# A change to a kernel

A Trainium2 kernel in Tile. Each change is traced through the code before it is run; then its result is given, and at the end why.

## The inputs

From the reference program:

~~~python
D_MODEL = 1024
BATCH = 1
SEQ = 256
DEPTH = 1
CHUNK = 64
N_META = 16
D_MIX = D_MODEL
ATT_W = D_MIX // 2
ATT_HEADS = 4
HEAD_DIM = ATT_W // (2 * ATT_HEADS)
ATT_Q = ATT_HEADS * 2 * HEAD_DIM
ATT_V = ATT_HEADS * 2 * HEAD_DIM
SSM_W = D_MIX - ATT_W
SSM_CG = 16
SSM_G = SSM_W // SSM_CG
SSM_N = 64
IN_COLS = 2 * ATT_Q + ATT_V + SSM_W
N_BUCKETS = 32
MAX_DISTANCE = 128
Q_BLOCK = 128
N_EXPERTS = 32
TOP_K = 4
D_FF = D_MODEL
SWIGLU_LIMIT = 7.0
SWIGLU_ALPHA = 1.702
MOE_BLOCK = 256
LN_EPS = 1e-5
NEG_INF = -1e30
DEEPNORM_ALPHA = (2.0 * DEPTH) ** 0.25
DEEPNORM_BETA = (8.0 * DEPTH) ** -0.25
kernel_name = "hymba_diffattn_s5_moe_deepnorm"
~~~

The reference program's inputs, by name, type and shape:

~~~text
x: float32 [1, 256, 1024]
meta_tokens: float32 [16, 1024]
ln_in_g: float32 [1024]
ln_in_b: float32 [1024]
rel_bias: float32 [32, 4]
w_in: float32 [1, 1024, 2048]
lambda_q1: float32 [1, 64]
lambda_k1: float32 [1, 64]
lambda_q2: float32 [1, 64]
lambda_k2: float32 [1, 64]
subln_g: float32 [1, 128]
a_re: float32 [1, 32, 64]
a_im: float32 [1, 32, 64]
log_step: float32 [1, 32]
b_re: float32 [1, 32, 64, 16]
b_im: float32 [1, 32, 64, 16]
c_re: float32 [1, 32, 16, 64]
c_im: float32 [1, 32, 16, 64]
d_skip: float32 [1, 512]
w_glu: float32 [1, 512, 512]
b_glu: float32 [1, 512]
w_out: float32 [1, 1024, 1024]
ln1_g: float32 [1, 1024]
ln1_b: float32 [1, 1024]
w_router: float32 [1, 1024, 32]
b_router: float32 [1, 32]
w_gate: float32 [1, 32, 1024, 1024]
b_gate: float32 [1, 32, 1024]
w_up: float32 [1, 32, 1024, 1024]
b_up: float32 [1, 32, 1024]
w_down: float32 [1, 32, 1024, 1024]
b_down: float32 [1, 32, 1024]
ln2_g: float32 [1, 1024]
ln2_b: float32 [1, 1024]
~~~

## The kernel

This version passes the check below. Parts that the changes do not touch are left out, as marked.

~~~python
import math
from contextlib import ExitStack
import numpy as np
import concourse.bass as bass
import concourse.tile as tile
from concourse import mybir
from concourse.bass import ds
from concourse._compat import with_exitstack
F32 = mybir.dt.float32
BF = mybir.dt.bfloat16
FR = mybir.dt.float32r
I32 = mybir.dt.int32
AF = mybir.ActivationFunctionType
OP = mybir.AluOpType
AX = mybir.AxisListType
PSUM = bass.MemoryType.PSUM
DRAM = bass.MemoryType.DRAM
D = 1024
NT = 256
NM = 16
NP = NT + NM
NE = 32
ALPHA = 2.0 ** 0.25
EPS = 1e-5
NB = 399
GROUPS = [[("f0", 64), ("f1", 64)], [(6, 64), (28, 32), (27, 32)], [(1, 128)], [(7, 64), (26, 32), (25, 32)],
          [(2, 128)], [(8, 64), (24, 32), (23, 32)], [(0, 128)], [(0, 64), (22, 32), (21, 32)],
          [(9, 64), (20, 32), (19, 32)], [(3, 128)], [(12, 64), (13, 64)], [(4, 128)], [(14, 64), (15, 64)],
          [(5, 128)], [(10, 64), (18, 32), (17, 32)], [(11, 64), (16, 32), (29, 32)]]
ORDER, CAPS, UNITS = [], [], []
for _g, _us in enumerate(GROUPS):
    _o = 0
    for _r, _m in _us:
        if _r not in ORDER:
            ORDER.append(_r)
            CAPS.append(0)
        _t = ORDER.index(_r)
        UNITS.append((_t, _g, _o, CAPS[_t], _m))
        CAPS[_t] += _m
        _o += _m
NG = len(GROUPS)
LOOP_AT = 28
MAGIC = 12582912.0
_SIN = [-1.0 / 6, 1.0 / 120, -1.0 / 5040, 1.0 / 362880, -1.0 / 39916800, 1.0 / 6227020800]
_COS = [-1.0 / 2, 1.0 / 24, -1.0 / 720, 1.0 / 40320, -1.0 / 3628800, 1.0 / 479001600, -1.0 / 87178291200]
_EXP = [1.0, 1.0 / 2, 1.0 / 6, 1.0 / 24, 1.0 / 120, 1.0 / 720, 1.0 / 5040]
PI1, PI2, PI3 = 3.140625, 253.0 / 2 ** 18, 170.0 / 2 ** 26
PI4 = math.pi - PI1 - PI2 - PI3
LAM_INIT = 0.8 - 0.6 * math.exp(-0.3 * 0)
LN2H, LN2L = 0.693359375, -2.12194440054690583e-4
def pap(ap, off, dims):
    return bass.AP(tensor=ap.tensor, offset=ap.offset + off, ap=[list(d) for d in dims])
@with_exitstack
def hybrid_layer(ctx, tc, I, out):
    nc = tc.nc
    V, S, G, T, SP = nc.vector, nc.scalar, nc.gpsimd, nc.tensor, nc.sync
    ctx.enter_context(tc.manual_schedule())
    per = ctx.enter_context(tc.tile_pool(name="per", bufs=1))
    low = ctx.enter_context(tc.tile_pool(name="low", bufs=1, reuse_waits="tile"))
    dram = ctx.enter_context(tc.tile_pool(name="scr", bufs=1, space=DRAM))
    psp = ctx.enter_context(tc.tile_pool(name="ps", bufs=1, space=PSUM))
    PS = psp.tile([128, 8, 512], F32, name="PS")
    bank = [0]
    def nb(n=1):
        b = bank[0]
        if b + n > 8:
            b = 0
        bank[0] = (b + n) % 8
        return b
    def slot(i, shape, name, dt=F32):
        return per.tile(shape, dt, name=name, tag=f"slot{i}")
    HALVED = (0, 2, 5, 8)
    def parts4(i, name, dt=F32):
        if i in HALVED:
            t_ = [slot(f"{i}{c}", [128, 2, D], name, dt) for c in "ab"]
            return [t_[k // 2][:, k % 2] for k in range(4)]
        t_ = slot(i, [128, 4, D], name, dt)
        return [t_[:, k] for k in range(4)]
    def lw(shape, name, dt=F32, tag=None, bufs=None):
        return low.tile(shape, dt, name=name, tag=tag or name, bufs=bufs)
    mid = ExitStack()
    mpool = mid.enter_context(tc.tile_pool(name="mid", bufs=1, side="right", reuse_waits="tile"))
    def mt(shape, name, dt=F32, tag=None):
        return mpool.tile(shape, dt, name=name, tag=tag or name)
    pre = ExitStack()
    pool = pre.enter_context(tc.tile_pool(name="pre", bufs=1, reuse_waits="tile"))
    def pt(shape, name, dt=F32, tag=None, bufs=None):
        return pool.tile(shape, dt, name=name, tag=tag or name, bufs=bufs)
    early = ExitStack()
    epool = early.enter_context(tc.tile_pool(name="early", bufs=1, reuse_waits="tile"))
    def et(shape, name, dt=F32):
        return epool.tile(shape, dt, name=name, tag=name)
    hr = per.tile([128, 2, D], F32, name="hr", tag="hr")
    xs5 = [slot(f"5{c}", [128, 2048], "xs5") for c in "ab"]
    xm = xs5[1][:16, 1024:2048]
    VR = pt([48, 128], "VR")
    VP = et([48, 128], "VP")
    ls = et([48, 2], "ls")
    lam4 = et([128, 4, 64], "lam4")
    def load(dst, name, off, dims):
        return SP.dma_start(dst, pap(I[name], off, dims))
    WIN = {}
    def load_win(name, s, c0, parts):
        n = 8 // parts
        if s in HALVED:
            ts = [slot(f"{s}{c}", [128, 4, 512], "w_" + name) for c in "ab"]
            WIN[name] = [t_[:, k] for t_ in ts for k in range(4)]
        else:
            t_ = slot(s, [128, 8, 512], "w_" + name)
            WIN[name] = [t_[:, k] for k in range(8)]
            ts = [t_[:, j * n:(j + 1) * n] for j in range(parts)]
        for j in range(parts):
            load(ts[j], "w_in", c0 + j * n * 128 * 2048,
                 [[2048, 128], [128 * 2048, n], [1, 512]])
    load(xm, "meta_tokens", 0, [[D, 16], [1, D]])
    load(hr[:, 0, :], "x", 0, [[D, 128], [1, D]])
    load(hr[:, 1, :], "x", 128 * D, [[D, 128], [1, D]])
    load(VR[0:8], "ln_in_g", 0, [[128, 8], [1, 128]])
    load(VR[8:16], "ln_in_b", 0, [[128, 8], [1, 128]])
    load(VP[0:16], "a_re", 0, [[128, 16], [1, 128]])
    load(VP[16:32], "a_im", 0, [[128, 16], [1, 128]])
    load(ls[32:48], "log_step", 0, [[2, 16], [1, 2]])
    for j, n in enumerate(("lambda_q1", "lambda_q2", "lambda_k1", "lambda_k2")):
        load(lam4[:, j, :], n, 0, [[0, 128], [1, 64]])
    load_win("u", 0, 1536, 2)
    eb = slot(6, [128, 4096], "eb")
    bt = eb[:, 3264:3776].rearrange("p (r a c) -> p r a c", r=2, a=16)
    for j, n in enumerate(("b_re", "b_im")):
        load(bt[:, j], n, 0, [[16, 128], [2048, 16], [1, 16]])
    load_win("q", 1, 0, 1)
    ct = et([128, 2, 4, 2, 64], "ct")
    for j, n in enumerate(("c_re", "c_im")):
        for d in range(2):
            load(ct[:, j, :, d], n, 0, [[64, 128], [8192, 4], [1, 64]])
    load(VR[16:20], "b_glu", 0, [[128, 4], [1, 128]])
    load(VR[20:21], "subln_g", 0, [[128, 1], [1, 128]])
    load(VR[21:25], "d_skip", 0, [[128, 4], [1, 128]])
    load(VR[25:33], "ln1_g", 0, [[128, 8], [1, 128]])
    load(VR[33:41], "ln1_b", 0, [[128, 8], [1, 128]])
    rb = et([32, 4], "rb")
    load(rb, "rel_bias", 0, [[4, 32], [1, 4]])
    s8a, s8b = slot("8a", [128, 2048], "s8a"), slot("8b", [128, 2048], "s8b")
    oh = s8b[:32, 1600:1600 + NB]
    load(oh, "bucket_onehot", 0, [[NB, 32], [1, NB]])
    load_win("k", 2, 512, 2)
    load_win("v", 3, 1024, 1)
    idi = et([128, 128], "idi", I32)
    G.iota(idi, pattern=[[1, 128]], base=0, channel_multiplier=-1)
    ident = per.tile([128, 128], F32, name="ident")
    V.tensor_scalar(ident, idi, 0.0, None, op0=OP.is_equal)
    mhalf = per.tile([128, 8], F32, name="mhalf")
    G.memset(mhalf, -0.5)
    AB = slot(4, [128, 2, 16, 4, 2, 16], "AB")
    B0, C0 = (s8a[:, j:j + 1024].rearrange("p (r a g c) -> p r a g c", r=2, a=16, g=2) for j in (0, 1024))
    p1, p2 = (s8b[:, j:j + 544].rearrange("p (r c) -> p r c", r=2) for j in (512, 1056))
    for t_ in (AB, B0, C0):
        x_ = t_.rearrange("p r a t g c -> p (r a t) g c") if t_ is AB else t_.rearrange("p r a g c -> p (r a) g c")
        G.memset(x_[0:64, :, 1], 0.0)
        G.memset(x_[64:128, :, 0], 0.0)
    def rstd_of(dst, var, bias, scale=1.0):
        V.tensor_scalar(dst, var, scale, bias, op0=OP.mult, op1=OP.add)
        G.tensor_tensor(dst, dst, mhalf[:dst.shape[0], :dst.shape[1]], op=OP.pow)
    st = et([128, 3, 2, 6], "st")
    mv = et([128, 3, 2], "mv")
    rs, ng = et([128, 3, 1], "rs"), et([128, 3, 1], "ng")
    rows = [(hr[:, 0, :], 128, 16), (hr[:, 1, :], 128, 144), (xm, 16, 0)]
    def norm_stats(j):
        src, n, _ = rows[j]
        for c in range(2):
            V.bn_stats(st[:n, j, c, :], src[:, c * 512:(c + 1) * 512])
        V.bn_aggr(mv[:n, j], st[:n, j])
        rstd_of(rs[:n, j], mv[:n, j, 1:2], EPS)
    def norm_act(j):
        src, n, _ = rows[j]
        V.scalar_tensor_tensor(ng[:n, j], mv[:n, j, 0:1], -1.0, rs[:n, j], op0=OP.mult, op1=OP.mult)
        S.activation(src, src, AF.Identity, bias=ng[:n, j], scale=rs[:n, j])
    def norm_rows(j):
        src, n, _ = rows[j]
        V.tensor_scalar(src, src, mv[:n, j, 0:1], rs[:n, j], op0=OP.subtract, op1=OP.mult)
    VC = per.tile([128, 96], F32, name="VC")
    hT = mt([128, 8, NP], "hT", tag="hTcat")
    A_RE, A_IM, LS = VC[:, 32:48], VC[:, 48:64], VC[:, 64:80]
    BGLU, DSK = VC[:, 16:20], VC[:, 21:25]
    norm_stats(2)
    norm_stats(0)
    norm_act(2)
    V.tensor_copy(VP[32:48].rearrange("p (a b) -> p a b", a=2), ls[32:48, :, None].to_broadcast([16, 2, 64]))
    norm_act(0)
    norm_stats(1)
    hb = [nb() for _ in range(8)]
    pb = hb[7]
    T.transpose(PS[:, pb, 280:296], VR[0:16], ident[:16, :16])
    def turn(j):
        src, n, o = rows[j]
        for db in range(8):
            T.transpose(PS[:, hb[db], o:o + n], src[:, db * 128:(db + 1) * 128], ident[:n, :n])
    V.tensor_copy(VC[:, 0:16], PS[:, pb, 280:296])
    turn(2)
    T.transpose(PS[:, pb, 304:352], VP, ident[:48, :48])
    turn(0)
    norm_rows(1)
    lt = et([128, 2, 64], "lt")
    V.tensor_tensor(lt, lam4[:, 0:2], lam4[:, 2:4], op=OP.mult)
    V.tensor_reduce(VC[:, 80:82], lt, axis=AX.X, op=OP.add)
    V.tensor_copy(VC[:, 32:80], PS[:, pb, 304:352])
    turn(1)
    def exp_poly(dst, xs, w, nm):
        xc, k, r, p = (et([128, w], f"{nm}{j}") for j in range(4))
        ki = et([128, w], nm + "i", I32)
        V.tensor_scalar(xc, xs, -87.0, 88.0, op0=OP.max, op1=OP.min)
        V.tensor_scalar(k, xc, 1.0 / math.log(2.0), MAGIC, op0=OP.mult, op1=OP.add)
        V.tensor_scalar(k, k, -MAGIC, None, op0=OP.add)
        V.scalar_tensor_tensor(r, k, -LN2H, xc, op0=OP.mult, op1=OP.add)
        V.scalar_tensor_tensor(r, k, -LN2L, r, op0=OP.mult, op1=OP.add)
        V.tensor_scalar(p, r, _EXP[6], None, op0=OP.mult)
        for c in _EXP[5::-1]:
            V.scalar_tensor_tensor(p, p, c, r, op0=OP.add, op1=OP.mult)
        V.tensor_scalar(ki, k, 127.0, 8388608.0, op0=OP.add, op1=OP.mult)
        V.scalar_tensor_tensor(dst, p, 1.0, ki.bitcast(F32), op0=OP.add, op1=OP.mult)
    def cmul(eng, dr, di, ar_, ai_, br_, bi_, u, v):
        eng.tensor_tensor(u, ar_, br_, op=OP.mult)
        eng.tensor_tensor(v, ai_, bi_, op=OP.mult)
        eng.tensor_tensor(dr, u, v, op=OP.subtract)
        eng.tensor_tensor(u, ar_, bi_, op=OP.mult)
        eng.tensor_tensor(v, ai_, br_, op=OP.mult)
        eng.tensor_tensor(di, u, v, op=OP.add)
    for db in range(8):
        if db % 2:
            S.activation(hT[:, db, :], PS[:, hb[db], :NP], AF.Identity, bias=VC[:, 8 + db:9 + db],
# ... lines 230 to 268 left out
    ED = eb[:, :3264].rearrange("p (j a c) -> p j a c", j=3, a=16)
# ... lines 270 to 274 left out
    def rotors(eng, k, ta, tb):
        n = min(2 ** k, 68 - 2 ** k)
        src = ED[:, 0:2, :, 0:n]
        ta, tb = (t_[:, :32 * n].rearrange("p (j a c) -> p j a c", j=2, a=16) for t_ in (ta, tb))
        for dst, fac in ((ta, cs), (tb, sn)):
            for j in range(2):
                eng.tensor_tensor(dst[:, j], src[:, j], fac[:, 1 + k, :, None].to_broadcast([128, 16, n]), op=OP.mult)
        new = ED[:, :, :, 2 ** k:2 ** k + n]
        eng.tensor_tensor(new[:, 0], ta[:, 0], tb[:, 1], op=OP.subtract)
        eng.tensor_tensor(new[:, 1], tb[:, 0], ta[:, 1], op=OP.add)
    for k in range(4):
        rotors(G, k, tq[4], tq[5])
    FW = pt([128, 2, 4, 16], "FW")
    RW = pt([128, 2, 4, 16], "RW")
# ... lines 289 to 311 left out
    def bc16(t_):
        return t_[:, :, None].to_broadcast([128, 16, 16])
    cmul(V, Bb[:, 0], Bb[:, 1], bc16(fr), bc16(fi), bt[:, 0], bt[:, 1], bu, bv)
    def products(ri, src, tab, op, ta, tb):
        def sv(j):
            return src[:, j][:, :, None, :].to_broadcast([128, 16, 4, 16])
        def tv(j):
            return tab[:, j].rearrange("p t a -> p a t")[:, :, :, None].to_broadcast([128, 16, 4, 16])
        V.tensor_tensor(ta, sv(0), tv(ri), op=OP.mult)
        V.tensor_tensor(tb, sv(1), tv(1 - ri), op=OP.mult)
        if op == "r":
            V.tensor_tensor(ta, tb, ta, op=OP.subtract)
        else:
            V.tensor_tensor(ta, ta, tb, op=OP.add if op == "+" else OP.subtract)
    def between_zeros(dst, ri, src):
        for g2 in range(2):
            h = slice(64 * g2, 64 * g2 + 64)
            S.activation(dst[h, ri, :, :, g2], src[h], AF.Copy)
# ... lines 330 to 347 left out
    b = nb()
    T.transpose(PS[:, b, 400:441], VR[0:41], ident[:41, :41])
    T.matmul(PS[:4, b, :NB], rb, oh, start=True, stop=True)
    strip = et([4, NB], "strip")
    S.activation(strip, PS[:4, b, :NB], AF.Copy)
    sd = dram.tile([4, NB], F32, name="sd")
    SP.dma_start(sd, strip)
    sz = dram.tile([128, 4 * NB], F32, name="sz")
# ... lines 356 to 361 left out
    CC = s8b[:, 0:512].rearrange("p (r a c) -> p r a c", r=2, a=16)
    for ri in range(2):
        b = nb()
        for fb in range(4):
            T.transpose(PS[:, b, fb * 128:(fb + 1) * 128], ct[:, ri, fb].rearrange("p d n -> p (d n)"), ident)
        sc = 1.0 if ri == 0 else -1.0
        for g2 in range(2):
# ... lines 369 to 375 left out
    def proj(name, fb, n0):
        b = nb()
        for kb in range(8):
            T.matmul(PS[:, b, :NP - n0], WIN[name][kb][:, fb * 128:(fb + 1) * 128], hT[:, kb, n0:],
                     start=(kb == 0), stop=(kb == 7))
        return PS[:, b, :NP - n0]
# ... lines 382 to 393 left out
    BAT = [slot(f"5{c}", [128, 16, 128], "BAT") for c in "ab"]
    for ri in range(2):
        for a in range(4):
            b = nb()
            for j in range(4):
                T.transpose(PS[:, b, j * 128:(j + 1) * 128],
                            AB[:, ri, 4 * a + j].rearrange("p t g c -> p (t g c)"), ident)
            srcv = PS[:, b].rearrange("p (j c) -> p j c", j=4)
            if a % 2:
# ... lines 403 to 410 left out
    def output_matrices(ri):
        products(ri, CC, FW, "+r"[ri], tmc[ri], pw)
        between_zeros(AB, ri, tmc[ri])
    MG = slot(1, [128, 2, 2048], "MG")
    load(MG[:, 1, :], "w_glu", 0, [[512, 128], [128 * 512, 4], [1, 512]])
    ML = MG[:, 0, :].rearrange("p (f q c) -> p f q c", f=4, q=4)
    WG = MG[:, 1, :].rearrange("p (k f) -> p k f", k=4)
    G.memset(MG[:, 0, :], 0.0)
    def residual_rows(n):
        for _ in range(n):
            i, h, j = rr_todo.pop(0)
            hf = hr[:, i, h * 512:(h + 1) * 512]
            V.tensor_tensor(hf, hf, bc[:, j, h * 512:(h + 1) * 512], op=(OP.mult, OP.add)[j])
    rr_todo = [(i, h, j) for i in range(2) for h in range(2) for j in range(2)]
    def rows_of(kb):
        a = 256 * (kb // 2) + kb % 2
        return slice(a, a + 255, 2)
    ring = [(9, 0), (6, 0), (6, 1), (3, 0), (3, 1), (4, 0), (4, 1), (2, 0), (8, 0), (2, 1), (8, 1), (1, 0), (1, 1),
            (5, 0), (0, 0), (5, 1), (0, 1), (7, 0), (7, 1)]
    NR = len(ring)
# ... lines 431 to 440 left out
    def chunk(c):
        t, w, j = stream[c]
        i, half = ring[c % NR]
        if i not in RT:
            if i == 7:
                t_ = npools["b"].tile([128, 4, D], F32, name="wx", tag="slot7")
# ... lines 447 to 469 left out
    def load_to(n):
        while nload[0] < min(n, len(stream)):
            chunk(nload[0])
            nload[0] += 1
    load_to(1)
    def split_w(j, s_, l_, ks):
        if j not in W_HI:
            W_HI[j], W_LO[j] = parts4(s_, "wh", FR), parts4(l_, "wl", FR)
        for k in ks:
            S.activation(W_HI[j][k], W_OUT[j][k], AF.Copy)
        for k in ks:
            V.tensor_sub(W_LO[j][k], W_OUT[j][k], W_HI[j][k].bitcast(F32))
    XS, VB = {}, {}
    def states_a(fb):
        vb = nb(2)
        for ri in range(2):
            for j in range(4):
                P = 4 * fb + j
                T.matmul(PS[:, vb + ri, j * 68:(j + 1) * 68], BAT[ri][:, P], u4[:, P, :], start=True, stop=True)
        VB[fb] = PS[:, vb:vb + 2, :272]
    def states_b(fb):
# ... lines 491 to 493 left out
        def b2(t_):
            return t_[:, None, :].to_broadcast([128, 2, 272])
# ... lines 496 to 505 left out
        X = pt([128, 2, 4, 68], "X", bufs=4)
# ... lines 507 to 509 left out
    PW, SC = {}, {}
# ... lines 511 to 527 left out
    def scores_b(h, i):
        s_, sm_, r_, nk = SC[h, i]
        V.reciprocal(r_, sm_)
        V.tensor_mul(r_[:, 1:2], r_[:, 1:2], lam)
        V.tensor_scalar(s_[:, 1, :nk], s_[:, 1, :nk], r_[:, 1:2], None, op0=OP.mult)
        w = aw[i][:, h]
        PW[h, i] = w
        V.scalar_tensor_tensor(w[:, :nk], s_[:, 0, :nk], r_[:, 0:1], s_[:, 1, :nk], op0=OP.mult, op1=OP.subtract)
    def values(h):
        vT = lw([128, NP], "vT", bufs=2)
        S.activation(vT, proj("v", h, 0), AF.Copy)
        return vT
    def value_rows(h, vT):
        b = nb()
        for blk, n in ((0, 128), (1, 128), (2, 16)):
            T.transpose(PS[:n, b, blk * 128:blk * 128 + 128], vT[:, blk * 128:blk * 128 + n], ident)
        S.activation(vr[:, 0:2, h * 128:(h + 1) * 128], PS[:, b, 0:256].rearrange("p (a e) -> p a e", a=2), AF.Copy)
        S.activation(vr[:16, 2, h * 128:(h + 1) * 128], PS[:16, b, 256:384], AF.Copy)
# ... lines 546 to 570 left out
    W_HI, W_LO, W_OUT = {}, {}, {}
# ... lines 572 to 586 left out
    lpool = late.enter_context(tc.tile_pool(name="late", bufs=1, reuse_waits="tile"))
    def lt_(shape, name, tag=None, bufs=None):
        return lpool.tile(shape, F32, name=name, tag=tag or name, bufs=bufs)
    kb_ = nb()
    for fb in range(4):
        for j in range(4):
            P = 4 * fb + j
# ... lines 594 to 603 left out
    for q in range(4):
        V.tensor_copy(m32[32 * q:32 * q + 32], ident[32 * q:32 * q + 32, 32 * q:32 * q + 32])
    for fb in range(4):
        V.tensor_scalar(Dm[:, fb], m32, DSK[:, fb:fb + 1], None, op0=OP.mult)
    def lag_b():
        KS = lt_([128, 4, 128], "KS", tag="y0")
        S.activation(KS, PS[:, kb_].rearrange("p (f c) -> p f c", f=4), AF.Copy)
        V.tensor_add(KS[:, :, 0:32], KS[:, :, 0:32], Dm)
        for j in range(4):
            for t in range(4):
                dst = ML[32 * t:32 * t + 32, :, j, 32 * t:128]
                srcv = KS[32 * j:32 * j + 32, :, 0:128 - 32 * t]
                if t < 2:
                    V.tensor_copy(dst, srcv)
                else:
                    S.activation(dst, srcv, AF.Copy)
# ... lines 620 to 640 left out
    OB, ON = {}, {}
    def av_a(i, between=None):
# ... lines 643 to 645 left out
        for h in range(4):
            tb = nb()
            for blk, n in blks:
                T.transpose(PS[:n, tb, blk * 128:blk * 128 + 128], PW[h, i][:, blk * 128:blk * 128 + n], ident)
            wT = lt_([128, 3, 128], "wT", bufs=2)
            S.activation(wT[:, :nf], PS[:, tb, :nf * 128].rearrange("p (a q) -> p a q", a=nf), AF.Copy)
# ... lines 652 to 663 left out
    def av_mm(i, h, wT, ob, blks, nf):
        for blk, n in blks:
            T.matmul(PS[:, ob, h * 128:(h + 1) * 128], wT[:n, blk], vr[:n, blk, h * 128:(h + 1) * 128],
                     start=(blk == 0), stop=(blk == nf))
    def av_b(i):
        ob = OB[i]
        ss = lt_([128, 4], "ss")
        on = lt_([128, 4, 128], "on")
        for h in range(4):
            S.activation(on[:, h], PS[:, ob, h * 128:(h + 1) * 128], AF.Square, accum_out=ss[:, h:h + 1])
        rstd_of(ss, ss, EPS, 1.0 / 128)
        V.tensor_tensor(on, PS[:, ob].rearrange("p (h e) -> p h e", h=4), ss[:, :, None].to_broadcast([128, 4, 128]),
                        op=OP.mult)
        ON[i] = on
    def av_c(i):
        b = nb()
        for h in range(4):
            T.transpose(PS[:, b, h * 128:(h + 1) * 128], ON[i][:, h], ident)
        srcv, c_ = PS[:, b].rearrange("p (h e) -> p h e", h=4), slice(i * 128, (i + 1) * 128)
        V.tensor_scalar(cat[:, 0:4, c_], srcv, subg, None, op0=OP.mult)
        V.scalar_tensor_tensor(cl[0][:, :, c_], srcv, subg, cat[:, 0:4, c_].bitcast(F32), op0=OP.mult, op1=OP.subtract)
    gy = pt([128, 4, NT], "gy", tag="qT")
    YT, HY = {}, {}
    def out_a(fb):
        b = nb()
        for j in range(4):
            P = 4 * fb + j
# ... lines 691 to 699 left out
    def out_b(f2):
        b = nb()
        for f in range(2):
            for t in range(4):
                T.transpose(PS[:, b, f * 256 + t * 64:f * 256 + t * 64 + 64],
                            YT[2 * f2 + f][:, t * 128:(t + 1) * 128], ident[:64, :64])
        hy, ya = (lt_([128, 2, 4, 64], f"y{j}") for j in range(2))
        S.activation(hy, PS[:, b].rearrange("p (f t c) -> p f t c", f=2, t=4), AF.Copy)
# ... lines 708 to 710 left out
        S.activation(ya, ya, AF.Tanh, scale=2.0 * math.sqrt(2.0 / math.pi))
        HY[f2] = hy, ya
    def out_c(f2):
        hy, ya = HY[f2]
        for f in range(2):
            V.scalar_tensor_tensor(gy[:, 2 * f2 + f].rearrange("p (c t) -> p t c", t=4), ya[:, f], 1.0, hy[:, f],
                                   op0=OP.add, op1=OP.mult)
# ... lines 718 to 735 left out
    def mix(i, kbs, fs=(0, 1)):
        for f in fs:
            for kb in kbs:
                o, q, k, c_ = PS[:, mb + 2 * i + f, :], kb // 4, kb % 4, slice(i * 128, (i + 1) * 128)
                f_ = slice(f * 512, (f + 1) * 512)
                T.matmul(o, cat[:, kb, c_], W_HI[q][k][:, f_], start=(kb == 0), stop=False)
                T.matmul(o, cat[:, kb, c_], W_LO[q][k][:, f_], start=False, stop=False)
                T.matmul(o, cl[q][:, k, c_], W_HI[q][k][:, f_], start=False, stop=(kb == 7))
    B96 = lw([96, 3, D], "B96", BF, tag="vr")
    def split_bias():
        bp = lw([96, D], "bp", BF, tag="sw")
        bq = lw([96, 2, D], "bq", BF, tag="aw1")
        S.activation(bp, bf, AF.Copy)
        V.tensor_sub(bf, bf, bp)
        S.activation(bq[:, 0], bf, AF.Copy)
        V.tensor_sub(bq[:, 1], bf, bq[:, 0])
        for p, src in enumerate((bp, bq[:, 0], bq[:, 1])):
            for j in range(3):
                V.tensor_copy(B96[32 * p:32 * p + 32, j], src[32 * j:32 * j + 32])
# ... lines 755 to 773 left out
    moe = ExitStack()
    wp = moe.enter_context(tc.tile_pool(name="moe", bufs=1, reuse_waits="tile"))
    def wt(shape, name, dt=F32, tag=None, bufs=None):
        return wp.tile(shape, dt, name=name, tag=tag or name, bufs=bufs)
    OH = {0: (wt([128, 2, 128], "ohp", bufs=2), wt([128, 2, 128], "gop"))}
    rps = [wt([128, 128], "rp", tag="gt", bufs=3) for _ in range(2)]
    PMs, Gs = wt([128, 2, NE], "PMs"), wt([128, 2, NE], "Gs")
    jp, io = wt([128, 128], "jp", I32, tag="tabi"), wt([128, 128], "io")
# ... lines 782 to 787 left out
    EI = wt([1, NE], "EI", I32)
    ks, Pm = wt([32, 4], "ks"), wt([32, NE], "Pm")
    kr, cm = wt([32, NE], "kr"), wt([32, NE], "cm")
    SI = {}
# ... lines 792 to 802 left out
    for q in range(3):
        V.tensor_copy(P96[32 * q:32 * q + 32, 0:2], ident[32 * q:32 * q + 32, 32 * q:32 * q + 2])
    for q in range(4):
        V.tensor_copy(s32[32 * q:32 * q + 32], ident[32 * q:32 * q + 32, 32 * q:32 * q + 32])
    def selector(t, eng):
        m = max(u[4] for u in UNITS if u[0] == t)
        if t not in SI:
            SI[t] = wt([96, 128], "si", BF, bufs=3)
        eng.tensor_copy(SI[t][:, :m], P96[:, t:t + 1].to_broadcast([96, m]))
    TB = {}
# ... lines 813 to 829 left out
    def turn1(i):
        TB[i] = nb(2)
        for db in range(8):
            T.transpose(PS[:, TB[i] + db // 4, (db % 4) * 128:(db % 4) * 128 + 128],
                        hr[:, i, db * 128:(db + 1) * 128], ident)
    def affine1(i, h, eng):
        hf = hr[:, i, h * 512:(h + 1) * 512]
        eng.tensor_tensor(hf, hf, bc1[0][:, h * 512:(h + 1) * 512], op=OP.mult)
        eng.tensor_tensor(hf, hf, bc1[1][:, h * 512:(h + 1) * 512], op=OP.add)
    RB = {}
    def route_a(i):
        b = RB[i] = nb()
        for db in range(8):
            srcv = PS[:, TB[i] + db // 4, (db % 4) * 128:(db % 4) * 128 + 128]
            g_, b_ = VC[:, 80 + db:81 + db], VC[:, 88 + db:89 + db]
            if i == 0 or db % 2:
                S.activation(h1T[:, db], srcv, AF.Identity, bias=b_, scale=g_)
            else:
                V.tensor_scalar(h1T[:, db], srcv, g_, b_, op0=OP.mult, op1=OP.add)
        for kb in range(8):
            q = kb % 4
            T.matmul(PS[32 * q:32 * q + 32, b, :128], wr[:, kb], h1T[:, kb], start=(kb < 4), stop=(kb >= 4))
    def route_b(i):
        b = RB[i]
        rp = rps[i]
        S.activation(rp, PS[:, b, :128], AF.Copy)
        T.matmul(PS[:, b, 128:160], rp, s32, start=True, stop=True)
    def route_c(i):
        V.tensor_tensor(lg[:, i], PS[:, RB[i], 128:160], brb, op=OP.add)
        V.max(m8[:, i], lg[:, i])
        V.tensor_scalar(nm1[:, i:i + 1], m8[:, i, 0:1], -1.0, None, op0=OP.mult)
        V.memset(m8[:, i, 4:8], 3e38)
        V.match_replace(rep[:, i], m8[:, i], lg[:, i], -3e38)
        V.tensor_scalar(Mb[:, i], rep[:, i], -1e38, None, op0=OP.is_lt)
        V.tensor_scalar(M_[:, i], rep[:, i], -1e38, None, op0=OP.is_lt)
        S.activation(ev[:, i], lg[:, i], AF.Exp, bias=nm1[:, i:i + 1])
    def places(i):
        b = nb()
        if i:
            T.matmul(PS[:, b, :NE], one, Mb[:, 0], start=True, stop=False)
        T.matmul(PS[:, b, :NE], tri, Mb[:, i], start=(i == 0), stop=True)
        V.scalar_tensor_tensor(PM[:, i], M_[:, i], -4096.0, PS[:, b, :NE], op0=OP.mult, op1=OP.add)
    def gates(i):
        V.scalar_tensor_tensor(Gt[:, i], ev[:, i], 1.0, M_[:, i], op0=OP.mult, op1=OP.mult,
                               accum_out=sm1[:, i:i + 1])
        V.reciprocal(sm1[:, i:i + 1], sm1[:, i:i + 1])
        V.tensor_scalar(Gt[:, i], Gt[:, i], sm1[:, i:i + 1], None, op0=OP.mult)
# ... lines 877 to 888 left out
    npools["b"] = tail.enter_context(tc.tile_pool(name="moeb", bufs=1, side="right", reuse_waits="tile"))
    acc = npools["b"].tile([128, 2, D], F32, name="acc", tag="acc")
# ... lines 891 to 906 left out
    RV, CO, KR = rk[:, 0:NE], rk[:, NE:NE + 3], rk[:, NE + 3:2 * NE + 3]
# ... lines 908 to 910 left out
    def sort_a():
        b = 7
        for i in range(2):
            T.matmul(PS[:, b, 0:NE], one, Mb[:, i], start=(i == 0), stop=(i == 1))
        for i in range(2):
            T.matmul(PS[:NE, b, 64:65], Mb[:, i], one[:, 0:1], start=(i == 0), stop=(i == 1))
        V.scalar_tensor_tensor(kr, PS[:NE, b, 0:NE], 32.0, KR[:NE], op0=OP.mult, op1=OP.add)
        V.tensor_copy(ks[:, 0:1], PS[:NE, b, 64:65])
        V.scalar_tensor_tensor(ks[:, 1:2], ks[:, 0:1], 32.0, CO[:NE, 0:1], op0=OP.mult, op1=OP.add)
        V.tensor_scalar(cm[:, 2:], kr[:, 2:], ks[:, 1:2], 0.0, op0=OP.is_gt, op1=OP.add, accum_out=ks[:, 2:3])
        V.tensor_add(ks[:, 2:3], ks[:, 2:3], CO[:NE, 1:2])
        V.tensor_scalar(Pm, RV[:NE], ks[:, 2:3], None, op0=OP.is_equal)
    def experts_by_position():
        T.matmul(PS[:1, 7, 96:128], CO[:NE, 2:3], Pm, start=True, stop=True)
        V.tensor_copy(EI, PS[:1, 7, 96:128])
    def sort_b():
        for i in range(2):
            for j, src in enumerate((PM, Gt)):
                T.transpose(PS[:NE, 4, (2 * j + i) * 128:(2 * j + i) * 128 + 128], src[:, i], ident)
        V.tensor_copy(tp, PS[:NE, 4].rearrange("p (a c) -> p a c", a=4))
    def sort_c():
        for a in range(4):
            T.matmul(PS[:, 5, a * 32:a * 32 + 32], tp[:, a], Pm, start=True, stop=True)
        V.tensor_copy(PMs, PS[:, 5, 0:64].rearrange("p (a c) -> p a c", a=2))
        V.tensor_copy(Gs, PS[:, 5, 64:128].rearrange("p (a c) -> p a c", a=2))
        for q in range(3):
            V.tensor_copy(P96[32 * q:32 * q + 32, 2:], Pm[:, 2:])
    tabi = wt([1, 2, 64], "tabi", I32)
    nover = wt([1, 1], "nover", I32)
    def list_overflow():
# ... lines 941 to 946 left out
        at = wt([128, 8], "at")
        vb = wt([128, 1], "vb", BF)
        V.tensor_copy(at[:, 0:2], PS[:, 7, 128:130])
        THR, POS = rk[:, 2 * NE + 3:2 * NE + 4], rk[:, 2 * NE + 4:2 * NE + 5]
# ... lines 951 to 964 left out
    def linb(n):
        b = lin[0]
        if b + n > 4:
            b = 0
        lin[0] = (b + n) % 4
        return b
    GT, XG, YC, GC = {}, {}, {}, {}
    def onehots(g, pm, gg, eng, parts=(0, 1)):
        if g not in OH:
            OH[g] = wt([128, 2, 128], "ohp", bufs=2), wt([128, 2, 128], "gop")
        for part in parts:
            dst = OH[g][part]
            for u in group_units[g]:
                t, _, o, s0, m = UNITS[u]
                for i in range(2):
                    iv = io[:, s0:s0 + m] if s0 + m <= 128 else io[:, 0:m]
                    pc = pm[:, i, t:t + 1]
                    if s0 + m > 128:
                        sh = wt([128, 1], "sh", bufs=4)
                        eng.tensor_scalar(sh, pc, -float(s0), None, op0=OP.add)
                        pc = sh
                    if part:
                        eng.tensor_scalar(dst[:, i, o:o + m], iv, pc, gg[:, i, t:t + 1], op0=OP.is_equal, op1=OP.mult)
                    else:
                        eng.tensor_scalar(dst[:, i, o:o + m], iv, pc, None, op0=OP.is_equal)
    def token_cols(xg, oh_, n, hs=(0, 1)):
        for h in hs:
            for k in range(4):
                db = 4 * h + k
                for i in range(2):
                    T.matmul(PS[:, 4 + h, k * 128:k * 128 + n], hr[:, i, rows_of(db)],
                             oh_[:, i, :n], start=(i == 0), stop=(i == 1))
            srcv = PS[:, 4 + h].rearrange("p (a t) -> p a t", a=4)[:, :, :n]
            if h:
                S.activation(xg[:, 4:8, :n], srcv, AF.Copy)
            else:
                V.tensor_copy(xg[:, 0:4, :n], srcv)
    def gate_rows(go, n):
        for i in range(2):
            T.transpose(PS[:n, 6, i * 128:i * 128 + 128], go[:, i, :n], ident)
        gt = wt([128, 256], "gt", bufs=3)
        S.activation(gt[:n], PS[:n, 6, :256], AF.Copy)
        return gt
    def places_and_gates(g, go, n):
        for i in range(2):
            T.transpose(PS[:n, 6, i * 128:i * 128 + 128], go[:, i, :n], ident)
        GT[g], GC[g] = wt([128, 256], "gt", FR, bufs=3), wt([128, 1], "gc1", bufs=3)
        V.tensor_scalar(GT[g][:n], PS[:n, 6, :256], 0.0, None, op0=OP.is_gt)
        S.activation(PS[:n, 6, :256], PS[:n, 6, :256], AF.Copy, accum_out=GC[g][:n])
    def gather(g):
        XG[g] = wt([128, 8, 128], "xgp", tag=f"xg{int(g == TWICE)}")
        n = sum(m for _, m in GROUPS[g])
        token_cols(XG[g], OH[g][0], n)
        if g == NG - 1:
            GT[g] = gate_rows(OH[g][1], n)
        else:
            places_and_gates(g, OH[g][1], n)
    def linear(sel, w, wk, xT, m, between=None):
        nf = 128 // m
        n = 512 if nf <= 2 else 256
        nbk = 2 if nf == 1 else 1
        b = linb(nbk)
        for f in range(1024 // n):
            o = PS[(f % nf) * m:(f % nf) * m + m, b + f // nf, :n]
            T.matmul(o, sel[:, :m], B96[:, w, f * n:f * n + n], start=True, stop=False)
        for kb in range(8):
            if between and kb in between:
                between[kb]()
            c = wk(kb)
            for f in range(1024 // n):
                T.matmul(PS[(f % nf) * m:(f % nf) * m + m, b + f // nf, :n], xT(kb),
                         c[:, f * n:f * n + n], start=False, stop=(kb == 7))
        return PS[:, b:b + nbk, :n]
    def in_place(t, w):
        return lambda kb: CH[place[t, w, kb // 2]][:, kb % 2]
    gk = {64: 1, 32: 0}
    def gate_act(r_, m, g):
        if m == 128:
            YC[g] = YC2[:, g % 2]
            g_ = YC[g].rearrange("p (a c) -> p a c", a=2)
        else:
            g_ = {64: G64, 32: G32}[m][:, gk[m]:gk[m] + 1]
            gk[m] ^= 1
        V.tensor_scalar(g_, r_, 7.0, None, op0=OP.min)
        S.activation(r_, g_, AF.Sigmoid, scale=1.702)
        V.tensor_tensor(g_, g_, r_, op=OP.mult)
        return g_
    def up_act(r_, g_):
        V.tensor_scalar(r_, r_, 7.0, -7.0, op0=OP.min, op1=OP.max)
        V.scalar_tensor_tensor(g_, r_, 1.0, g_, op0=OP.add, op1=OP.mult)
    def transposed(u_, m):
        nf = 128 // m
        for a in range(u_.shape[1]):
            nk = u_.shape[2] // 128
            b = 6 + misc[0]
            misc[0] ^= 1
            for k in range(nk):
                T.transpose(PS[:, b, k * 128:k * 128 + 128], u_[:, a, rows_of(k)], ident)
            V.tensor_copy(yT[:, 4 * a:4 * a + nk], PS[:, b, :nk * 128].rearrange("p (k s) -> p k s", k=nk))
        if m == 128:
            return lambda kb: yT[:, kb]
        q = 8 // nf
        return lambda kb: yT[:, kb % q, (kb // q) * m:(kb // q) * m + m]
    def unfold(dst, o, r_, m):
        if m == 128:
            S.activation(dst.rearrange("p (a c) -> p a c", a=2), r_, AF.Copy)
        else:
            n = r_.shape[2]
            for f in range(128 // m):
                d_, s_ = dst[o:o + m, f * n:f * n + n], r_[f * m:f * m + m, 0]
                if f % 2:
                    V.tensor_copy(d_, s_)
                else:
                    S.activation(d_, s_, AF.Copy)
    def add_rows(gt, yc, n):
        for i in range(2):
            for h in range(2):
                b = 4 + h
                T.matmul(PS[:, b], gt[:n, i * 128:(i + 1) * 128], yc[:n, h * 512:(h + 1) * 512], start=True, stop=True)
                V.tensor_tensor(acc[:, i, h * 512:(h + 1) * 512], PS[:, b], acc[:, i, h * 512:(h + 1) * 512], op=OP.add)
    ACT, inside, YT_OF, pending = {}, {}, {}, []
    yT = None
    def unit_in(u, w):
        t, g, o, s0, m = UNITS[u]
        xg = XG[g]
        r_ = linear(SI[t], w, in_place(t, w), lambda kb: xg[:, kb, o:o + m], m, inside.get((t, w)))
        if w == 0:
            ACT[u] = gate_act(r_, m, g)
        else:
            up_act(r_, ACT[u])
    def turn_early(u):
        YT_OF[u] = transposed(ACT.pop(u), UNITS[u][4])
    def unit_out(u):
        t, g, o, s0, m = UNITS[u]
        r_ = linear(SI[t], 2, in_place(t, 2), YT_OF.pop(u) if u in YT_OF else transposed(ACT.pop(u), m), m)
        if g not in YC:
            YC[g] = YC2[:, g % 2]
        unfold(YC[g], o, r_, m)
    def combine(g):
        n = sum(m for _, m in GROUPS[g])
        hi = wt([128, D], "hi", FR, tag=f"xg{int(g not in (TWICE - 2, TWICE - 1))}")
        S.activation(hi[:n], YC[g][:n], AF.Identity, scale=GC[g][:n])
        V.scalar_tensor_tensor(lo[:n], YC[g][:n], GC[g][:n], hi[:n].bitcast(F32), op0=OP.mult, op1=OP.subtract)
        pending.append((g, n, hi))
    def sum_pending():
        while pending:
            scatter(*pending.pop(0))
    def scatter(g, n, hi):
        for i in range(2):
            for h in range(2):
                for j, part in enumerate((hi, lo)):
                    T.matmul(PS[:, 4 + 2 * i + h], GT[g][:n, i * 128:(i + 1) * 128], part[:n, h * 512:(h + 1) * 512],
                             start=(j == 0), stop=(j == 1))
        for i in range(2):
            V.tensor_tensor(acc[:, i].rearrange("p (h c) -> p h c", h=2), PS[:, 4 + 2 * i:6 + 2 * i],
                            acc[:, i].rearrange("p (h c) -> p h c", h=2), op=OP.add)
    def overflow():
        n = nc.values_load(nover[0:1, 0:1], min_val=0, max_val=64)
        with tc.For_i(0, n) as i:
            m = 64
            e = SP.value_load(tabi[0:1, 1, ds(i, 1)], min_val=0, max_val=NE - 1)
            t = V.value_load(tabi[0:1, 0, ds(i, 1)], min_val=0, max_val=NE - 1)
            pc, gc = wt([128, 2], "pc"), wt([128, 2], "gc")
            th = wt([128, 1], "th")
            V.tensor_copy(th, tabs[:, 1, ds(i, 1)])
            V.tensor_copy(pc, PMs[:, :, ds(t, 1)].rearrange("p a b -> p (a b)"))
            V.tensor_copy(gc, Gs[:, :, ds(t, 1)].rearrange("p a b -> p (a b)"))
            V.tensor_scalar(pc, pc, th, None, op0=OP.subtract)
            sel = wt([96, 128], "si", BF, bufs=3)
            V.tensor_copy(sel[:, :m], P96[:, ds(t, 1)].to_broadcast([96, m]))
            oh_, go = wt([128, 2, 128], "ohp", bufs=2), wt([128, 2, 128], "gop")
            for a in range(2):
                V.tensor_scalar(oh_[:, a, :m], io[:, :m], pc[:, a:a + 1], None, op0=OP.is_equal)
                V.tensor_scalar(go[:, a, :m], io[:, :m], pc[:, a:a + 1], gc[:, a:a + 1], op0=OP.is_equal, op1=OP.mult)
            xg = wt([128, 8, 128], "xgp", tag="xg1")
            token_cols(xg, oh_, m)
            gt = gate_rows(go, m)
            def streamed(w):
                tiles = {}
                def get(kb):
                    tiles[kb] = YC2[:, kb % 2]
                    src = I[("w_gate", "w_up", "w_down")[w]]
                    j = kb // 2
                    two = src[0][ds(e, 1), j * 256:(j + 1) * 256, :].rearrange("o (p k) f -> p (o k f)", p=128)
                    SP.dma_start(tiles[kb], two[:, kb % 2 * D:(kb % 2 + 1) * D])
                    return tiles[kb]
                return get
            g_ = gate_act(linear(sel, 0, streamed(0), lambda kb: xg[:, kb, :m], m), m, None)
            up_act(linear(sel, 1, streamed(1), lambda kb: xg[:, kb, :m], m), g_)
            r_ = linear(sel, 2, streamed(2), transposed(g_, m), m)
            yc = YC2[:, 0]
            unfold(yc, 0, r_, m)
            add_rows(gt, yc, m)
    group_units = [[u for u in range(len(UNITS)) if UNITS[u][1] == g] for g in range(NG)]
    pos_units = {t: [u for u in range(len(UNITS)) if UNITS[u][0] == t] for t in range(NE)}
    first_pos = [min(u[0] for u in UNITS if u[1] == g) for g in range(NG)]
    last_pos = [max(u[0] for u in UNITS if u[1] == g) for g in range(NG)]
    def prepare(g, eng):
        onehots(g, PMs, Gs, eng)
        gather(g)
        if g == NG - 1:
            m = GROUPS[g][-1][1]
            for i in range(2):
                T.transpose(PS[:m, 6, i * 128:i * 128 + 128], OH[g][1][:, i, 128 - m:], ident)
            GT[NG] = wt([128, 256], "gt", bufs=3)
            S.activation(GT[NG][:m], PS[:m, 6, :256], AF.Copy)
    def out_pos(t):
        for u in pos_units[t]:
            unit_out(u)
        for g in range(NG):
            if last_pos[g] == t:
                combine(g)
        if t == LOOP_AT:
            sum_pending()
            overflow()
        load_to(place[t, 2, 3] + 1 + NR)
    def first_done():
        sort_b()
        nonlocal yT
        yT = lw([128, 8, 128], "yT", tag="as")
        for i in range(2):
            G.tensor_scalar(acc[:, i], hr[:, i], ALPHA, None, op0=OP.mult)
    def rest_of_first():
        sort_c()
        places_and_gates(0, OH[0][1], n0)
    between = {(0, 0): first_done, (0, 1): rest_of_first, (1, 0): list_overflow}
    TWICE = [g for g in range(NG) if first_pos[g] == last_pos[g - 1]][0]
    XG[0] = wt([128, 8, 128], "xgp", tag="xg0")
    lo = slot("9b", [128, D], "lo", FR)
    n0 = sum(m for _, m in GROUPS[0])
    onehots(0, PM, Gt, V, (0,))
    affine1(1, 1, V)
    sort_a()
    token_cols(XG[0], OH[0][0], n0, (0,))
    experts_by_position()
    def second_half():
        token_cols(XG[0], OH[0][0], n0, (1,))
        gates(0)
        gates(1)
        onehots(0, PM, Gt, V, (1,))
    def so_far(i, h, b):
        T.matmul(PS[:, b], ident, acc[:, i, h * 512:(h + 1) * 512], start=True, stop=False)
    inside[0, 0] = {4: second_half}
    def earlier_units(i, h, b):
        g, o = NG - 1, UNITS[-1][2]
        T.matmul(PS[:, b], GT[g][:o, i * 128:(i + 1) * 128], YC[g][:o, h * 512:(h + 1) * 512], start=False, stop=False)
    rows_ = [(0, 0, 4), (0, 1, 5), (1, 0, 2), (1, 1, 3)]
    inside[NE - 1, 0] = {2 * j: lambda j=j: so_far(*rows_[j]) for j in range(4)}
    inside[NE - 1, 1] = {2 * j: lambda j=j: earlier_units(*rows_[j]) for j in range(4)}
    for t in range(NE):
        if 2 <= t + 1 < NE:
            selector(t + 1, G)
        if t == NE - 1:
            out_pos(t - 1)
            lin[0] = 0
        for w in range(2):
            if t and w and t < NE - 1:
                inside[t, w] = {2: sum_pending}
            for u in pos_units[t]:
                if t and w and u == pos_units[t][-1] and t < NE - 1:
                    inside[t, w][4] = lambda: turn_early(pos_units[t - 1][0])
                unit_in(u, w)
            if (t, w) in between:
                between[t, w]()
            n = place[t, w, 3] + 1 + NR
            load_to(min(n, place[LOOP_AT, 2, 3] + 1 + 4) if t == LOOP_AT + 1 else n)
        for g in range(1, NG):
            if first_pos[g] == t + 1:
                prepare(g, G)
        if 0 < t < NE - 1:
            out_pos(t - 1)
        if t == LOOP_AT + 1:
            bc2 = per.tile([128, 2, D], F32, name="bc2", tag="hr")
            load(bc2[:, 0, :], "ln2_g", 0, [[0, 128], [1, D]])
            load(bc2[:, 1, :], "ln2_b", 0, [[0, 128], [1, D]])
            m = GROUPS[-1][-1][1]
            GL = YC2[:, NG % 2].rearrange("p (f c) -> p f c", f=4)
            G.memset(GL, 0.0)
            for f in range(128 // m):
                S.activation(GL[f * m:f * m + m, f], GT[NG][:m], AF.Copy)
    (u_,) = pos_units[NE - 1]
    t, g, o, _, m = UNITS[u_]
    lin[0] = 0
    r_ = linear(SI[t], 2, in_place(t, 2), transposed(ACT.pop(u_), m), m)
    n = r_.shape[2]
    yf = G32[:, gk[32]]
    V.tensor_copy(yf, r_[:, 0])
    for i, h, b in rows_:
        for f in range(2 * h, 2 * h + 2):
            T.matmul(PS[:, b, f % 2 * n:f % 2 * n + n], GL[:, f, i * 128:(i + 1) * 128], yf, start=False,
                     stop=(f % 2 == 1))
    st = [[wt(x_, f"f{k}", bufs=2) for k, x_ in enumerate(([128, 2, 6], [128, 2], [128, 1], [128, 1]))] for _ in range(2)]
    ps = [[PS[:, b] for i_, _, b in rows_ if i_ == i] for i in range(2)]
    os_ = [[acc[:, i, h * 512:(h + 1) * 512] for h in range(2)] for i in range(2)]
    ln_g, ln_b = ([bc2[:, j, h * 512:(h + 1) * 512] for h in range(2)] for j in range(2))
    def stats(i):
        s1, m1, r1, _ = st[i]
        for h in range(2):
            V.bn_stats(s1[:, h], ps[i][h])
        V.bn_aggr(m1, s1)
        rstd_of(r1, m1[:, 1:2], EPS)
    def centre(i, h):
        V.scalar_tensor_tensor(os_[i][h], ps[i][h], st[i][1][:, 0:1], ln_g[h], op0=OP.subtract, op1=OP.mult)
    def finish(i, h):
        V.scalar_tensor_tensor(os_[i][h], os_[i][h], st[i][2], ln_b[h], op0=OP.mult, op1=OP.add)
    def store(i, h):
        SP.dma_start(pap(out, i * 128 * D + h * 512, [[D, 128], [1, 512]]), os_[i][h])
    stats(0)
    centre(0, 0)
    _, m1, r1, ng = st[0]
    V.scalar_tensor_tensor(ng, m1[:, 0:1], -1.0, r1, op0=OP.mult, op1=OP.mult)
    S.activation(os_[0][1], ps[0][1], AF.Identity, bias=ng, scale=r1)
    G.tensor_tensor(os_[0][1], os_[0][1], ln_g[1], op=OP.mult)
    finish(0, 0)
    store(0, 0)
    stats(1)
    G.tensor_tensor(os_[0][1], os_[0][1], ln_b[1], op=OP.add)
    store(0, 1)
    centre(1, 0)
    centre(1, 1)
    for h in range(2):
        finish(1, h)
        store(1, h)
    tail.close()
    moe.close()
def bucket_onehot():
    m = np.zeros((32, NB), np.float32)
    lo = [0, 1, 2, 3, 4, 5, 6, 7, 8, 12, 16, 23, 32, 46, 64, 91]
    for s in range(NB):
        d = s - 271
        n = abs(d)
        m[max(j for j in range(16) if n >= lo[j]) + (16 if d > 0 else 0), s] = 1.0
    return m
def order_table():
    e = np.arange(NE)
    m = np.zeros((128, 2 * NE + 5), np.float32)
    m[:, :NE] = [100 + int(r[1]) if isinstance(r, str) else r for r in ORDER]
    m[:NE, NE] = np.where(e < 2, 1e6, 31 - e)
    m[:NE, NE + 1] = np.where(e < 2, 100 + e, 0)
    m[:NE, NE + 2] = e
    m[:, NE + 3:2 * NE + 3] = 31 - e
    m[:, 2 * NE + 3] = [CAPS[p % NE] + 64 * (p // NE) for p in range(128)]
    m[:, 2 * NE + 4] = np.arange(128) % NE
    return m
_INS = ["x", "meta_tokens", "ln_in_g", "ln_in_b", "rel_bias", "w_in", "lambda_q1", "lambda_k1", "lambda_q2",
        "lambda_k2", "subln_g", "a_re", "a_im", "log_step", "b_re", "b_im", "c_re", "c_im", "d_skip", "w_glu",
        "b_glu", "w_out", "ln1_g", "ln1_b", "w_router", "b_router", "w_gate", "b_gate", "w_up", "b_up",
        "w_down", "b_down", "ln2_g", "ln2_b"]
def layout(inputs):
    arrays = {n: np.ascontiguousarray(inputs[n]) for n in _INS}
    arrays["bucket_onehot"] = bucket_onehot()
    arrays["order_table"] = order_table()
    return arrays
def kernel(**inputs):
    import concourse.bacc as bacc
    from concourse.bass_utils import run_bass_kernel_spmd
    nc = bacc.Bacc("TRN2", target_bir_lowering=False, num_devices=1, dynamic_dma_scratch_size=256)
    arrays = {f"in_{n}": a for n, a in layout(inputs).items()}
    I = {n[3:]: nc.dram_tensor(n, a.shape, mybir.dt.from_np(a.dtype), kind="ExternalInput").ap()
         for n, a in arrays.items()}
    out = nc.dram_tensor("out", (1, NT, D), F32, kind="ExternalOutput").ap()
    with tile.TileContext(nc) as tc:
        hybrid_layer(tc, I, out)
    r = run_bass_kernel_spmd(nc, [arrays], core_ids=[0])
    return r.results[0]["out"]
~~~

## The check

Each version is built for the chip and then run in the instruction-level simulator with its race detector on. The run must end, and the outputs must be finite and agree with the reference within bounds. A version can fail by a data race, a semaphore race, a deadlock, NaN or inf, wrong values, a read of memory that it has not written, or a refusal by the build. The simulator fills memory that was never written with NaN and refuses most reads of bytes that still belong to an earlier tile. Tile gives a tile its slot at its first write; tiles of one tag take their slots in the order in which the code first writes them, while other ready work may be reordered; a deadlock over slots is found when the kernel is built. The race detector takes semaphore waits and drains, with what follows from them, as order. Queue order serves between TensorE's matmuls and transposes, except in the row-tile case below; on another engine it does not order a compute instruction's write after an earlier compute instruction's read, whatever the distance. It also counts as data races, when nothing orders them, two engines on one PSUM bank and 32-partition quadrant, reads included; two matmuls from different row tiles of one tiling mode into one bank and quadrant; and two Pool instructions in which different Q7 cores both read or both write the same 16 partitions, the cores being counted from each operand's start partition. A wait on an engine's compute instruction covers its earlier compute instructions. Most reads of SBUF or PSUM bytes last written under another tensor's name are refused, padding included.

## Change 1, to the kernel above

~~~diff
--- before.py
+++ after.py
@@ -24,9 +24,9 @@
 EPS = 1e-5
 NB = 399
 GROUPS = [[("f0", 64), ("f1", 64)], [(6, 64), (28, 32), (27, 32)], [(1, 128)], [(7, 64), (26, 32), (25, 32)],
-          [(2, 128)], [(8, 64), (24, 32), (23, 32)], [(0, 128)], [(0, 64), (22, 32), (21, 32)],
-          [(9, 64), (20, 32), (19, 32)], [(3, 128)], [(12, 64), (13, 64)], [(4, 128)], [(14, 64), (15, 64)],
-          [(5, 128)], [(10, 64), (18, 32), (17, 32)], [(11, 64), (16, 32), (29, 32)]]
+          [(4, 128)], [(9, 64), (20, 32), (19, 32)], [(0, 128)], [(0, 64), (22, 32), (21, 32)],
+          [(12, 64), (13, 64)], [(14, 64), (15, 64)], [(2, 128)], [(8, 64), (24, 32), (23, 32)], [(5, 128)],
+          [(10, 64), (18, 32), (17, 32)], [(3, 128)], [(11, 64), (16, 32), (29, 32)]]
 ORDER, CAPS, UNITS = [], [], []
 for _g, _us in enumerate(GROUPS):
     _o = 0
~~~

### Trace

1. The diff has one hunk, in GROUPS. Groups 4, 5 and 8 to 14 get other ranks. The number of groups, group 0 to 3, 6, 7 and 15, and the multiset of (rank, width) stay. Affected through ORDER, CAPS, UNITS, first_pos and last_pos: YC2 halves (`g % 2`), tags "gt" and "gc1" (3 bufs), "ohp", "gop", "xg0"/"xg1", `lo`, and the widths at each position.

2. ORDER after: f0 0, f1 1, 6 2, 28 3, 27 4, 1 5, 7 6, 26 7, 25 8, 4 9, 9 10, 20 11, 19 12, 0 13, 22 14, 21 15, 12 16, 13 17, 14 18, 15 19, 2 20, 8 21, 24 22, 23 23, 5 24, 10 25, 18 26, 17 27, 3 28, 11 29, 16 30, 29 31. All 32 ranks appear once. Rank 0 still has 128 + 64, so CAPS[13] = 192. `order_table` is derived from ORDER and CAPS, so the host table follows. The unit filling of list_overflow is partly left out; nothing rests on it here.

3. TWICE: first_pos[7] = 13 = last_pos[6], so TWICE = 7 still. The hi tags for groups 5 and 6 keep "xg0". Group 5 still holds positions 10 to 12, group 6 position 13 and group 7 positions 13 to 15. This closes.

4. YC2: does a 128-wide unit overwrite a half still needed? `YC[g] = YC2[:, g % 2]` is written in unit_in, w = 0. Group 12 (position 24) takes half 0; group 10 (position 20) was combined in iteration 21. Group 14 (position 28) takes half 0; group 12 was combined in iteration 25. GL takes `YC2[:, NG % 2]`, half 0, after `out_pos(t - 1)` in iteration 29, where combine(14) has read it and overflow has run. Group 15 uses half 1. This closes.

5. LOOP_AT = 28: position 28 is now rank 3, the 128-wide group 14, with last_pos[14] = 28. `out_pos(28)` does unit_out, combine(14), sum_pending, overflow. Overflow writes both YC2 halves after combine(14) has read half 0. ACT of position 29 lies in G64, and `gk[64] ^= 1` sends overflow's gate to the other half. This closes.

6. Tag "gt", `bufs=3`: how many are alive at once? `prepare(g, G)` allocates GT[g] in iteration first_pos[g] - 1. The last reader is `scatter`: combine(g) comes in `out_pos(t - 1)` of iteration last_pos + 1, and `inside[t, w] = {2: sum_pending}` runs it in iteration last_pos + 2.
Middle trips: prepare(11) in iteration 20 leaves 9 (last 19), 10 and 11 alive: three. prepare(13) in iteration 24 leaves 11, 12 and 13: three.

7. Last trip: first_pos[15] = 29, so prepare(15) runs in iteration 28. GT[13] has last_pos 27; its scatter comes in iteration 29. GT[14] has last_pos 28. `GT[g] = gate_rows(OH[g][1], n)` makes a third live tile. Then prepare, for `g == NG - 1`, adds `GT[NG] = wt([128, 256], "gt", bufs=3)`: a fourth. Formerly group 14 held positions 26 to 28 and group 13 ended at 25, scattered in iteration 27, so three were alive.

8. Could sum_pending in iteration 28 free GT[13] earlier? It runs inside `unit_in`, w = 1, but combine(13) is appended by out_pos(27), which comes after prepare(15) in that iteration. In iteration 28 pending holds nothing from group 13. No.

9. Could reordering rescue it? `S.activation(GT[NG][:m], PS[:m, 6, :256], AF.Copy)` needs the slot of GT[13], so it waits for scatter(13). scatter(13) with i = 1, h = 0 reads GT[13] and writes `PS[:, 4 + 2 * i + h]`, bank 6, with start=True. That write must wait for the activation's read of bank 6, which stands earlier in the code. Each waits for the other. The kernel also uses `tc.manual_schedule()`, and combine(13) has its own `S.activation` behind the blocked one; the Trainium skill states ScalarE's queue is strict FIFO. The cycle closes either way.

10. Remaining: "gc1" gets no tile for group 15, so its three suffice. `lo` has one combine pending at a time, because last positions are distinct and sum_pending runs in the next iteration. ring and place go by position, as far as printed (chunk is partly left out).

11. Finding: four live "gt" tiles on three slots, with the fourth's write depending on a later scatter that itself depends on that write's PSUM read. This is certain on every schedule and met when slots are assigned, before any value exists. No earlier fault was found. The forecast is a deadlock found by the build.

Verdict before the run: it deadlocks (chance of passing: 3 in 100).

### Result

The version deadlocked.

~~~text
DeadlockException: Deadlock detected!
Tile gt_5602 (needed by I-5603, InstActivation from kernel.py::1170) is waiting for a slot of tag 'gt' (without tag= or offset=, a tile's tag is its name) of pool 'moe' (bufs=3); all of that tag's slots are held by gt_5034, gt_5452, gt_5598.
If the tiles on a line above must be live at the same time, raise bufs= for their tag or give some of them another tag.
  line 1326, in kernel: with tile.TileContext(nc) as tc:
~~~

## Trying a fix

Steps 7 to 9 found this. `gt_5602` is `GT[NG]`; by that count `gt_5034`, `gt_5452` and `gt_5598` are groups 13, 14 and 15. The repair writes `GT[NG]` after scatter(13), yet before overflow takes the single "gop" slot, adding no buffer.

~~~diff
--- before.py
+++ after.py
@@ -1163,10 +1163,10 @@
         onehots(g, PMs, Gs, eng)
         gather(g)
-        if g == NG - 1:
-            m = GROUPS[g][-1][1]
-            for i in range(2):
-                T.transpose(PS[:m, 6, i * 128:i * 128 + 128], OH[g][1][:, i, 128 - m:], ident)
-            GT[NG] = wt([128, 256], "gt", bufs=3)
-            S.activation(GT[NG][:m], PS[:m, 6, :256], AF.Copy)
+    def last_unit_gates():
+        m = GROUPS[-1][-1][1]
+        for i in range(2):
+            T.transpose(PS[:m, 6, i * 128:i * 128 + 128], OH[NG - 1][1][:, i, 128 - m:], ident)
+        GT[NG] = wt([128, 256], "gt", bufs=3)
+        S.activation(GT[NG][:m], PS[:m, 6, :256], AF.Copy)
     def out_pos(t):
         for u in pos_units[t]:
@@ -1232,4 +1232,6 @@
             if first_pos[g] == t + 1:
                 prepare(g, G)
+        if t == LOOP_AT + 1:
+            last_unit_gates()
         if 0 < t < NE - 1:
             out_pos(t - 1)
~~~

In iteration 29 `sum_pending` scatters group 13 before the moved lines, so `GT[NG]` joins only groups 14 and 15. `out_pos(28)` scatters group 14 before overflow, leaving one slot for the loop's tile. The transposes read "gop" before the loop reuses it. Bank 6 is busier there, but its accesses are ordered in code. No space is added. The remaining risk is a fault in the new order of ranks that the build's stop hid. Chance of passing: 88 in 100.

The patched version passed the check.

The run confirms that building `GT[NG]` after scatter(13) removes the deadlock, and that the new order of ranks then passes the rest of the check; the patched version was not run on a chip. It cures the fault for the check, and change 1 stays whole. It gives up the earlier placing: the two transposes and the copy now follow iteration 29's `unit_in` calls, and `OH[NG - 1]` is kept until then.

## Why change 1 failed

The rule is that a tile beyond `bufs` can be first written only if some tile that holds a slot can have its last use without waiting, directly or through other work, for that write. After the change `scatter(13)` needs the result of `combine(13)`, whose activation stands behind the waiting copy on ScalarE. It comes from `bufs=3` on the tag "gt" and from how Tile hands out the slots of one tag. Before the change, group 13 ended at position 25 and was scattered in iteration 27, so its slot was free by the time `prepare(15)` and its extra tile came in iteration 28.

On a chip. The build stops while the instructions are being ordered, so no program exists and nothing reaches a chip.

The trace in hindsight. The forecast was right. Steps 6 to 9 decided it, and they hold. The result settles the question of step 9, whether reordering could free GT[13] in time: it did not. The message confirms the tag, the count of three and the waiting activation. It does not name the bank 6 dependency, which follows from the printed code. The patched version bears out the order as the cause, since it still has three slots. Steps 2 and 10 set aside the left-out lines of list_overflow and chunk; the finding does not rest on them.

To carry over. When a change reorders groups in a rotating schedule, recount the live tiles of each tag at the last trip too, including an extra tile made only there, and check that the last reader of the slot to be reused does not wait for the first write of the tile that takes it. A reader that stands before that write in the code is the plain way to meet this; one that stands after it needs a check of its dependencies and its engine's queue.
